# A change to a kernel

A Trainium2 kernel in raw Bass. Each change is traced through the code before it is run; then its result is given, and at the end why.

## The inputs

From the reference program:

~~~python
D_MODEL = 1024
BATCH = 1
SEQ = 128
DEPTH = 2
DEC_BATCH = 1
DEC_SEQ = 256
PAST_LEN = 128
GRID_W = 64
N_MIXERS = 2
N_HYENA_LAYERS = (DEPTH + 1) // 2
N_ATTN_LAYERS = DEPTH // 2
SHORT_CONV = 3
FILTER_HIDDEN = 64
N_BANDS = 16
POS_EMB_DIM = 1 + 2 * N_BANDS
DECAY_TARGET = 1e-2
FAST_DECAY_PCT = 0.3
SLOW_DECAY_PCT = 1.5
N_HEADS = 16
HEAD_DIM = D_MODEL // N_HEADS
WIN_ROWS = 8
WIN_COLS = 16
Q_BLOCK = 128
N_GROUPS = 4
EXPERTS_PER_GROUP = 4
N_EXPERTS = N_GROUPS * EXPERTS_PER_GROUP
TOP_K = 2
D_EXPERT = 512
DEEPNORM_ALPHA = (2 * DEPTH) ** 0.25
DEEPNORM_BETA = (8 * DEPTH) ** -0.25
LN_EPS = 1e-5
kernel_name = 'hybrid_hyena_natten_hmoe_diffusion_step'
~~~

The reference program's inputs, by name, type and shape:

~~~text
x_prompt: float32 [1, 128, 1024]
x_sample: float32 [1, 256, 1024]
cache_k: float32 [1, 1, 16, 128, 64]
cache_v: float32 [1, 1, 16, 128, 64]
c: float32 [1, 1024]
c_ctx: float32 [1024]
w_ada: float32 [2, 1024, 6144]
b_ada: float32 [2, 6144]
ln_g: float32 [2, 2, 1024]
ln_b: float32 [2, 2, 1024]
hy_w_in: float32 [1, 1024, 3072]
hy_b_in: float32 [1, 3072]
hy_conv_w: float32 [1, 3, 3072]
hy_conv_b: float32 [1, 3072]
hy_f_w1: float32 [1, 33, 64]
hy_f_b1: float32 [1, 64]
hy_f_w2: float32 [1, 64, 64]
hy_f_b2: float32 [1, 64]
hy_f_w3: float32 [1, 64, 2048]
hy_f_freq: float32 [1, 64]
hy_decay: float32 [1, 2048]
hy_d: float32 [1, 1024]
hy_w_out: float32 [1, 1024, 1024]
hy_b_out: float32 [1, 1024]
na_w_qkv: float32 [1, 1024, 3072]
na_b_qkv: float32 [1, 3072]
na_rpb: float32 [1, 16, 15, 31]
na_w_out: float32 [1, 1024, 1024]
na_b_out: float32 [1, 1024]
moe_w_group: float32 [2, 1024, 4]
moe_b_group: float32 [2, 4]
moe_w_expert: float32 [2, 1024, 16]
moe_b_expert: float32 [2, 16]
moe_w_up: float32 [2, 16, 1024, 1024]
moe_w_down: float32 [2, 16, 512, 1024]
~~~

## The kernel

This version passes the check below. Parts that the changes do not touch are left out, as marked.

~~~python
import math
from contextlib import ExitStack
import numpy as np
import concourse.bass as bass
from concourse import mybir
D = 1024
KT = D // 128
PROMPT, SAMPLE = 128, 256
TOK = PROMPT + SAMPLE
TT = TOK // 128
COND = [0, 1, 1]
DEPTH = 2
# ... lines 13 to 15 left out
PAIRS = HEADS // 2
# ... lines 17 to 24 left out
PAD = TOK + 3
# ... lines 26 to 28 left out
RING = 6
EXTRA = 5
ADA_W, IN_W, OUT_W, QKV_W = 12, 6, 2, 6
MOE_W = 3 * EXPERTS
COND_SEG = [("cond0", 0, 0, 1), ("cond1", 0, 1, 1), ("cond2", 0, 2, 2), ("cond3", 0, 11, 1),
            ("cond4", 1, 0, 1), ("cond5", 1, 1, 1), ("cond6", 1, 2, 1), ("cond7", 1, 3, 1)]
DOTS = [[4, 5, 6, 7, 8, 9, 10], [4, 5, 6, 7, 8, 9, 10, 11]]
DOT_ROWS = [4 * len(pieces) for pieces in DOTS]
# ... lines 37 to 42 left out
W_AT, W_SLOT, W_COUNT, W_PREV = {}, [], [], []
def place_weights():
    free, held, last, loads = list(range(RING)), [], {}, {}
    for name in LOAD_ORDER:
        n = PIECES.get(name, 1)
        W_AT[name] = len(W_SLOT)
# ... lines 49 to 66 left out
def ending(l):
    return [(f"out{l}_00", 1), (f"out{l}_01", 1), (f"out{l}_10", 1), (f"xf{l}_0", 2), (f"out{l}_11", 1), (f"logit{l}_0", 1), (f"tok{l}_0", 2),
            (f"out{l}_20", 1), (f"xf{l}_1", 2), (f"out{l}_21", 1), (f"logit{l}_1", 1), (f"tok{l}_1", 2),
            (f"gf{l}", 1), (f"xf{l}_2", 2), (f"logit{l}_2", 1), (f"tok{l}_2", 2), (f"rank{l}", 1)]
G_AT = {}
# ... lines 72 to 81 stand in the diff
def bank_of(g):
    shift = 0
    for first, fixed, bank in (("out0_00", "xf0_2", 4), ("xm1_0", "xm1_0", 0), ("out1_00", "xf1_2", 4)):
        if g >= G_AT[first]:
            shift = bank - G_AT[fixed] % 8
    return (g + shift) % 8
def ada_row(n):
    return 0 if n == 0 else 2 * n - 1
def ada_col(n, count):
    return min(2 * n + 2, 2 * count - 1)
V_ADA, V_CC, V_CS, V_BQK = 0, 96, 104, 112
V_BIN, V_CW, V_CB = 128, 152, 224
V_LNG, V_LNB = 248, 280
V_COLS = 312
# ... lines 96 to 160 left out
def build(nc, A, y_prompt, y_sample, new_k, new_v):
# ... lines 162 to 164 left out
    AX = mybir.AxisListType.X
    ctx = ExitStack()
    with ctx:
        origin = (nc.sbuf_base + 31) // 32 * 32
        def at(name, shape, offset, dt=f32):
            return nc.alloc_sbuf_tensor_at(name, shape, dt, offset=origin + offset)
        RA = RING * 16384
# ... lines 172 to 174 left out
        RM = RK + 24576
        RS = RM + 15872
# ... lines 177 to 181 left out
        uT = at("uT", [128, KT, PAD], RA + 12288)
# ... lines 183 to 194 left out
        x0T = at("x0T", [128, KT, PAD], RX0)
        dabs = at("dabs", [128, 2 * D], RX0)
        ones = at("ones", [1, 128], RS + 12288)
        mh2 = at("mh2", [128, TOK], RX0 + 8192)
        qT = at("qT", [128, KT, TOK], RX0)
        tok = at("tok", [128, TT, D], RTOK)
        fw3 = at("fw3", [128, D], RTOK)
# ... lines 202 to 207 stand in the diff
        rows = at("rows", [128, 2, D], RK)
        row_beta = at("row_beta", [128, D], RA + 12288)
        rows_moe = at("rows_moe", [128, 3, D], RK + 8192)
        PT = at("PT", [128, 2, 2, 384], RK)
# ... lines 212 to 215 left out
        P = at("P", [128, 3, 2, 384], RM + 4096)
# ... lines 217 to 246 left out
        ohT = at("ohT", [128, TT, 128], RM + 10496)
# ... lines 248 to 253 left out
        arow_at = [at("arow0", [128, 2, 512], RS + 12288 + 4096), at("arow1", [128, 2, 512], RS + 12288)]
# ... lines 255 to 260 left out
        yg = at("yg", [128, 2, 256], o + 6144)
        skip = at("skip", [128, D], o); o += 8192
        first = at("first", [128, V_COLS + 136], o); o += 4 * V_COLS + 544
        VT, ident, cols = first[:, 0:V_COLS], first[:, V_COLS:V_COLS + 128], first[:, V_COLS + 128:V_COLS + 136]
        mod = [at(f"mod{l}", [128, 48, 2], o + 384 * l) for l in range(2)]; o += 768
        scond = at("scond", [128, KT, 32], o); o += 1024
        cond_sum = at("cond_sum", [128, 2], o); o += 32
# ... lines 268 to 274 left out
        ps = [ctx.enter_context(nc.psum_tensor(f"bank{i}", [128, 512], f32)) for i in range(8)]
        def sem(name):
            return ctx.enter_context(nc.semaphore(name))
        w_loaded = [sem(f"w_loaded{r}") for r in range(RING + EXTRA)]
        expert_done = [sem(f"expert_done{l}") for l in range(DEPTH)]
        group_ready = sem("group_ready")
        evacuated = [sem(f"evacuated{b}") for b in range(8)]
        first_in, x_in, filt_in, rows_in, rows_moe_in, moe_in, att_in, dft_in = (
            sem(n) for n in ("first_in", "x_in", "filt_in", "rows_in", "rows_moe_in", "moe_in", "att_in", "dft_in"))
        scond_ready, mod_ready, scond_zero = sem("scond_ready"), sem("mod_ready"), sem("scond_zero")
        cond_sum_ready = sem("cond_sum_ready")
        sb_ready, dot_done = sem("sb_ready"), sem("dot_done")
        ones_ready, in0_half, row_ready = sem("ones_ready"), sem("in0_half"), sem("row_ready")
# ... lines 288 to 293 stand in the diff
        guards_ready, z_ready, z_used, u_ready, Y_ready = (
            sem(n) for n in ("guards_ready", "z_ready", "z_used", "u_ready", "Y_ready"))
        var_ready, sd_ready, mean_ready, norm_done, ln_done, dve_step = (
            sem(n) for n in ("var_ready", "sd_ready", "mean_ready", "norm_done", "ln_done", "dve_step"))
        ex_ready, ex_done, M_ready, nb_ready, idx_ready = (
            sem(n) for n in ("ex_ready", "ex_done", "M_ready", "nb_ready", "idx_ready"))
        s_ready, max_ready, p_ready, rden_ready, t_ready, pv_done, o_evac, bias_in, pad_ready = (
            sem(n) for n in ("s_ready", "max_ready", "p_ready", "rden_ready", "t_ready", "pv_done", "o_evac",
                             "bias_in", "pad_ready"))
        pt_ready = [sem(f"pt_ready{i}") for i in range(2)]
        scaled = [sem(f"scaled{i}") for i in range(2)]
        bias_in = [sem(f"bias_in{i}") for i in range(3)]
        kv_out = sem("kv_out")
        spread_ready, spread_evac, wk_ready, acc_ready, eye_ready, eps_ready = (
            sem(n) for n in ("spread_ready", "spread_evac", "wk_ready", "acc_ready", "eye_ready", "eps_ready"))
        y_out = sem("y_out")
        slots_cleared = [sem(f"slots_cleared{l}") for l in range(DEPTH)]
        slots = [nc.dram_tensor(f"slots{l}", [(MAX_BLOCKS + 4) * SLOT_TOK, D], f32).ap() for l in range(DEPTH)]
        moe_sems = []
        for l in range(DEPTH):
            moe_sems.append({n: sem(f"{n}{l}") for n in (
                "oh_pair", "oh_moved", "oh_ready", "gathered", "xgs_ready", "idx_i_ready", "slots_filled", "x_added", "rows0_in", "rows1_in", "xgT_ready", "up_ready", "sa_ready",
                "he_ready", "heT_ready", "y_ready", "ysb_ready", "yg_ready", "ohk_ready", "ohT_ready", "srow_ready", "combined")})
# ... lines 317 to 327 stand in the diff
        def cond_rows(l):
            return ring[W_SLOT[W_AT[f"sb{l}"]]]
        def wait_weights(eng, i):
            eng.wait_ge(w_loaded[W_SLOT[i]], 16 * W_COUNT[i])
        def wait_group(eng, g):
            eng.wait_ge(group_ready, g + 1)
        def wait_evacuated(eng, g):
            eng.wait_ge(evacuated[g % 8], g // 8 + 1)
        def wait_all_evacuated(eng, end):
            for g in range(end - 8, end):
                wait_evacuated(eng, g)
        @block.sync
        def _(sp):
# ... lines 341 to 353 left out
            def wait_slot_free(i):
# ... lines 355 to 369 left out
                sp.wait_ge(group_ready, last_group(j) + 1)
# ... lines 371 to 381 left out
            def experts(l):
# ... lines 383 to 395 left out
                for i in range(MOE_W):
# ... lines 397 to 403 left out
                    elif i == RING and l == 0:
                        for j in range(KT):
                            wait_evacuated(sp, G_AT["inv"] + j)
                    elif i == RING or i == RING + 1:
                        sp.wait_ge(group_ready, G_AT[f"out{l}_21"] + 1)
                        if l == 1:
                            sp.wait_ge(kv_out, 32)
                    elif i == RING + 2:
                        sp.wait_ge(group_ready, G_AT[f"tok{l}_2"] + 2)
# ... lines 413 to 425 left out
            def cond(k):
                seg, l, n0, count = COND_SEG[k]
                for n in range(count):
                    load(W_AT[seg] + n, A["w_ada"][l][:, (n0 + n) * 512:(n0 + n + 1) * 512], 8)
            def load_named(name):
                kind, _, n = name.partition("_")
# ... lines 432 to 489 left out
        def _(pool):
# ... lines 491 to 499 left out
            nc.gpsimd.memset(zt[:], 0.0).then_inc(guards_ready, 1)
            nc.gpsimd.memset(acc[:], 0.0).then_inc(guards_ready, 1)
# ... lines 502 to 504 left out
            pool.wait_ge(group_ready, G_AT["in_0"] + 4)
# ... lines 506 to 513 left out
            def load_rows(l, bias):
                row_to_all(rows[:, 0, :], bias, D).then_inc(rows_in, 16)
# ... lines 516 to 518 left out
            def moe_side(l):
# ... lines 520 to 526 left out
                nc.gpsimd.memset(yg[:], 0.0).then_inc(S["yg_ready"], 2)
                nc.gpsimd.memset(ohT[:], 0.0).then_inc(S["ohT_ready"], 1)
                for t in range(TT):
                    for h in range(2):
                        wait_evacuated(pool, G_AT[f"tok{l}_{t}"] + h)
# ... lines 532 to 539 left out
                pool.wait_ge(evacuated[G_AT[f"gf{l}"] % 8], G_AT[f"gf{l}"] // 8 + 1)
                total = whole_pairs(pool.value_load(NBi[0:1, 32:33], min_val=EXPERTS, max_val=MAX_BLOCKS))
                with pool.Fori(0, total - 1) as g:
                    pool.wait_ge(S["ysb_ready"], g + 1)
                    for c in range(2):
                        nc.gpsimd.tensor_tensor(yg[:, c, :], ysb[:], gate_s[:, c, :], ALU.mult).then_inc(S["yg_ready"], 1)
            pool.wait_ge(Y_ready, 3)
            load_rows(0, A["hy_b_out"])
            pool.wait_ge(group_ready, G_AT["inv"] + KT)
# ... lines 549 to 569 left out
        def _(pe):
            def bank(g):
                if g >= 8:
                    wait_evacuated(pe, g - 8)
                return ps[bank_of(g)]
            def mm(out, lhsT, rhs, first=True, last=True):
                return nc.tensor.matmul(out, lhsT, rhs, start=first, stop=last)
            def cond(name, l, n0, count):
                for n in range(count + 1):
                    if n < count:
                        i = W_AT[name] + n
                        out = bank(G_AT[name] + ada_row(n))
                        wait_weights(pe, i)
                        w = w_view(i, 8, 512)
                        for k in range(KT):
                            q = slice(32 * (k % 4), 32 * (k % 4) + 32)
                            last = mm(out[q, :], scond[:, k, :], w[:, k, :], k < 4, k >= 4)
                        last.then_inc(group_ready, 1)
                    if n >= 1:
                        out = bank(G_AT[name] + ada_col(n - 1, count))
                        wait_evacuated(pe, G_AT[name] + ada_row(n - 1))
                        for f in range(4):
# ... lines 592 to 597 stand in the diff
                        g = G_AT[name] + 2 * (c - conds[0]) + h
                        out = bank(g)
                        for j in range(4):
                            col = mod[l][:, first_col + 4 * h + j, c:c + 1]
                            last = mm(out[:, j * 128:(j + 1) * 128], col.to_broadcast([128, 128]), ident[:])
                        last.then_inc(group_ready, 1)
            def transpose_tiles(name, src, count):
                for j in range(count):
                    out = bank(G_AT[name] + j)
                    for t in range(TT):
                        last = nc.tensor.transpose(out[:, t * 128:(t + 1) * 128], src[:, t, j * 128:(j + 1) * 128], ident[:])
                    last.then_inc(group_ready, 1)
            def turn_tile(name, src, t):
                for h in range(2):
# ... lines 612 to 614 left out
                    last.then_inc(group_ready, 1)
            def x_block(j, t):
                return x[:, t, j * 128:(j + 1) * 128]
            def to_tokens(name, src):
                for t in range(TT):
                    for h in range(2):
# ... lines 621 to 623 left out
                        last.then_inc(group_ready, 1)
            pe.wait_ge(mlp_in, 16)
            mm(bank(G_AT["mlp0"])[0:FH, 0:TOK], fw1, feat).then_inc(group_ready, 1)
            pe.wait_ge(row_ready, 1)
            pe.wait_ge(ones_ready, 1)
            for c in range(4):
                mm(bank(G_AT["decay"] + c)[:, :], ones[:], dabs[0:1, 512 * c:512 * c + 512]).then_inc(group_ready, 1)
            pe.wait_ge(mh_ready, 1)
            mm(bank(G_AT["mlp1"])[:, 0:TOK], fw2, mh1[:]).then_inc(group_ready, 1)
# ... lines 633 to 637 left out
            for t in range(TT):
                for h in range(2):
                    for d in range(2):
                        f = slice(d * FH, (d + 1) * FH)
                        mm(bank(G_AT[f"filt{t}"] + 2 * h + d)[:, :], mh2[f, t * 128:(t + 1) * 128],
                           fw3[f, h * 512:(h + 1) * 512]).then_inc(group_ready, 1)
# ... lines 644 to 649 left out
            def spectrum_into(out, q, h, cos_src, sin_src):
                cs = slice(h * 512, (h + 1) * 512)
                for r, src in enumerate((cos_src, sin_src)):
                    if q == 0:
                        last = mm(out[r][:, :], (Cp, Sp)[r], src[:, 0, cs])
                    else:
                        for k in range(2):
                            last = mm(out[r][:, :], (Cs, Ss)[r][:, k, (q - 1) * 128:q * 128], src[:, 1 + k, cs],
                                      k == 0, k == 1)
# ... lines 659 to 665 stand in the diff
                if s == 0:
                    pe.wait_ge(in0_half, 16)
# ... lines 668 to 673 stand in the diff
                                last.then_inc(group_ready, 1)
                else:
                    wait_weights(pe, i)
                for f in range(4 if s > 0 else 0):
                    out = bank(G_AT[f"in_{s}"] + f)
                    for k in range(KT):
                        last = mm(out[:, 0:TOK], w[:, k, f * 128:(f + 1) * 128], hT0[:, k, :], k == 0, k == KT - 1)
                    last.then_inc(group_ready, 1)
                if s == 0:
                    pe.wait_ge(dft_in, 32)
                    for q in range(3):
# ... lines 685 to 700 stand in the diff
                out = bank(G_AT["inv"] + j)
                js = slice(j * 128, (j + 1) * 128)
                mm(out[:, 0:128], Y[:, 0, 0, js], Cpi, True, False)
                mm(out[:, 0:128], Y[:, 0, 1, js], Spi, False, True)
                n = 0
                for q in range(2):
                    for r in range(2):
                        last = mm(out[:, 128:TOK], Y[:, 1 + q, r, js], (Ci, Si)[r][:, q, :], n == 0, n == 3)
                        n += 1
                last.then_inc(group_ready, 1)
# ... lines 711 to 713 left out
            def project_out(l, src):
                def half(t, h):
# ... lines 716 to 721 left out
                    last.then_inc(group_ready, 1)
                def turn(t):
                    for h in range(2):
# ... lines 725 to 728 left out
                        last.then_inc(group_ready, 1)
                def logits(t):
                    out = bank(G_AT[f"logit{l}_{t}"])
                    for h in range(2):
                        wait_evacuated(pe, G_AT[f"xf{l}_{t}"] + h)
                        for k in range(4 * h, 4 * h + 4):
                            last = mm(out[:, 0:20], hT[:, k, t * 128:(t + 1) * 128], wr[:, k, :], k == 0, k == KT - 1)
                    last.then_inc(group_ready, 1)
# ... lines 737 to 758 left out
                last.then_inc(group_ready, 1)
# ... lines 760 to 762 left out
            def moe(l):
# ... lines 764 to 781 left out
                last.then_inc(group_ready, 1)
# ... lines 783 to 793 left out
                def gather(n):
                    for t in range(TT):
                        for j in range(4):
                            last = mm(ps[1 - n // 2][32 * j:32 * j + 32, 0:256], hot[n % 2][:, t, :], tok[:, t, 256 * j:256 * j + 256],
                                      t == 0, t == TT - 1)
                    last.then_inc(S["gathered"], 1)
                def combine(done, end=False):
                    for r in range(TT):
                        if r == 2:
# ... lines 803 to 809 stand in the diff
                    return last
                def groups_of(e):
                    return pe.value_load(NBi[0:1, bass.ds(e, 1)], min_val=1, max_val=MAX_NB)
                def expert(e, nb, base):
# ... lines 814 to 817 left out
                    wup = [w_view(i0 + c, 4, 1024) for c in range(2)]
# ... lines 819 to 842 left out
                    mm(ps[0][0:2, 0:2], ident[:, 0:2], ident[:, 0:2]).then_inc(expert_done[l], 1)
# ... lines 844 to 884 left out
            for s in range(4):
# ... lines 886 to 888 left out
                for f in range(4):
# ... lines 890 to 892 left out
                    last.then_inc(group_ready, 1)
            for h in range(2):
# ... lines 895 to 897 left out
                for t in range(TT):
# ... lines 899 to 901 left out
                    last.then_inc(group_ready, 1)
            for h in range(2):
# ... lines 904 to 906 left out
                last.then_inc(group_ready, 1)
# ... lines 908 to 965 left out
        def _(act):
            act.wait_ge(first_in, 16)
            act.wait_ge(scond_zero, 1)
            nc.scalar.activation(scond[:, :, 0:2].rearrange("p k c -> p c k"),
                                 VT[:, V_CC:V_CC + 16].rearrange("p (c k) -> p c k", c=2), ACT.Silu).then_inc(scond_ready, 1)
            def cond(name, l, n0, count):
                for n in range(count + 1):
                    if n < count:
                        g = G_AT[name] + ada_row(n)
                        wait_group(act, g)
                        nc.scalar.activation(arow_at[l][:, (n0 + n) % 2, :], ps[bank_of(g)][:, :], ACT.Copy
                                             ).then_inc(evacuated[g % 8], 1)
                    if n >= 1:
                        g = G_AT[name] + ada_col(n - 1, count)
                        f = 4 * (n0 + n - 1)
# ... lines 981 to 986 stand in the diff
            nc.scalar.activation(mh1[:], marg[0:FH, :], ACT.Sin).then_inc(mh_ready, 1)
            for c in range(4):
                wait_evacuated(act, G_AT["decay"] + c)
            decays(0)
# ... lines 991 to 993 left out
            cond(*COND_SEG[0])
# ... lines 995 to 997 left out
            def condition_rows(l):
                wait_weights(act, W_AT[f"sb{l}"])
                both = cond_rows(l)[:, 0:2 * D]
                nc.scalar.activation(both, both, ACT.Silu).then_inc(sb_ready, 1)
            def spectrum_sin(q):
                for h in range(2):
                    g = G_AT[f"filtK{q}"] + 2 * h + 1
                    wait_group(act, g)
                    nc.scalar.activation(K[:, q, 1, h * 512:(h + 1) * 512], ps[bank_of(g)][:, :], ACT.Copy).then_inc(evacuated[g % 8], 1)
            def modulate_odd(name, l, shift, scale, dst=hT):
                for j in range(1, KT, 2):
                    g = G_AT[name] + j
                    wait_group(act, g)
                    for c, (a, b) in enumerate(((0, PROMPT), (PROMPT, TOK))):
                        last = nc.scalar.activation(dst[:, j, a:b], ps[bank_of(g)][:, a:b], ACT.Identity,
                                                    bias=mod[l][:, shift + j, c:c + 1], scale=mod[l][:, scale + j, c:c + 1])
                    last.then_inc(evacuated[g % 8], 1)
            act.wait_ge(mod_ready, 1)
            act.wait_ge(taps_ready, 3)
# ... lines 1017 to 1022 stand in the diff
                if n >= 2:
                    act.wait_ge(z_used, n - 1)
                for a, b, at_ in SEQ_AT:
# ... lines 1026 to 1048 stand in the diff
            def deviation(n, t):
                act.wait_ge(var_ready, TT * n + t + 1)
                nc.scalar.activation(sd[:, 0, t:t + 1], mv[:, t, 1:2], ACT.Sqrt, bias=credit[:, 7:8]).then_inc(sd_ready, 1)
            def center_tile(n, t):
                act.wait_ge(mean_ready, TT * n + t + 1)
                spans = [(x[:, t, hs], hs) for hs in (slice(0, 512), slice(512, 1024))] if n % 2 == 0 else acc_spans(t)
                for i, (src, cs) in enumerate(spans):
                    ins = nc.scalar.activation(x[:, t, cs], src, ACT.Identity, bias=sd[:, 2, t:t + 1], scale=sd[:, 0, t:t + 1])
                    if len(spans) == 2 or i % 2 == 1:
                        ins.then_inc(norm_done, 1)
            def modulate_upper(name, l, shift, scale, t):
# ... lines 1060 to 1062 left out
                for j in range(4):
                    last = nc.scalar.activation(hT[:, 4 + j, t * 128:(t + 1) * 128], ps[bank_of(g)][:, j * 128:(j + 1) * 128], ACT.Identity,
                                                bias=mod[l][:, shift + 4 + j, c:c + 1], scale=mod[l][:, scale + 4 + j, c:c + 1])
                last.then_inc(evacuated[g % 8], 1)
            def rows_of(l, t):
                for h in range(2):
                    g = G_AT[f"tok{l}_{t}"] + h
                    wait_group(act, g)
                    nc.scalar.activation(tok[:, t, :].rearrange("a (j m p) -> a m j p", j=4, m=KT)[:, 4 * h:4 * h + 4, :, :],
                                         ps[bank_of(g)][:, :].rearrange("a (m j p) -> a m j p", m=4, j=4), ACT.Copy
                                         ).then_inc(evacuated[g % 8], 1)
            def moe(l):
# ... lines 1075 to 1084 left out
                nc.scalar.activation(gate_s[:].rearrange("p c n -> p (c n)"), ps[bank_of(g)][:, :], ACT.Copy).then_inc(evacuated[g % 8], 1)
                nc.scalar.activation(eye_alpha[:], ident[:], ACT.Copy, scale=ALPHA).then_inc(eye_ready, 1)
# ... lines 1087 to 1091 left out
                for k in range(2):
                    nc.scalar.activation(wk_all[:, k, :], ps[6 + k][:, 0:TOK], ACT.Copy).then_inc(spread_evac, 1)
                act.wait_ge(spread_ready, 2 * l + 2)
                nc.scalar.activation(pos_all[:, 1, :], ps[7][:, 0:TOK], ACT.Copy).then_inc(spread_evac, 1)
                for n in (1, 2):
                    act.wait_ge(S["gathered"], n + 1)
                    nc.scalar.activation(group_row[n % 2][:], ps[2 - n][:, 0:256], ACT.Copy).then_inc(S["xgs_ready"], 1)
# ... lines 1099 to 1106 left out
                def result(g):
                    act.wait_ge(S["y_ready"], g + 1)
                    act.wait_ge(S["yg_ready"], g * 2 + 2)
                    nc.scalar.activation(ysb[:], ps[1][:, 0:256], ACT.Copy).then_inc(S["ysb_ready"], 1)
# ... lines 1111 to 1141 left out
                nc.scalar.activation(sd[:, 1, 0:1], credit[:, 7:8], ACT.Copy).then_inc(rows_landed, 1)
# ... lines 1143 to 1146 left out
            for j in range(KT):
                g = G_AT["qk"] + KT + j
                wait_group(act, g)
                nc.scalar.activation(kT[:, j, :], ps[bank_of(g)][:, 0:TOK], ACT.Identity,
                                     bias=VT[:, V_BQK + KT + j:V_BQK + KT + j + 1]).then_inc(evacuated[g % 8], 1)
# ... lines 1152 to 1155 left out
            for h in range(2):
                g = G_AT["kctx"] + h
                wait_group(act, g)
                nc.scalar.activation(kst[:, h * 512:(h + 1) * 512], ps[bank_of(g)][:, :], ACT.Copy).then_inc(evacuated[g % 8], 1)
# ... lines 1160 to 1164 left out
            def exponentials(u):
                for i in range(2):
                    m = slice(2 * u + i, 2 * u + i + 1)
                    act.wait_ge(max_ready, 2 * u + i + 1)
                    if u < PAIRS:
                        if u >= 3 and i == 0:
                            act.wait_ge(t_ready, u - 2)
                        ins = nc.scalar.activation(P[:, u % 3, i, 0:128], ps[2 * (u % 2) + i][:, 0:128], ACT.Exp,
                                                   bias=nmax[:, m], accum_out=den[:, m])
                    else:
                        ins = nc.scalar.activation(P[:, u % 3, i, :], P[:, u % 3, i, :], ACT.Exp, bias=nmax[:, m],
                                                   scale=-1.0, accum_out=den[:, m])
                    ins.then_inc(p_ready, 1)
            def turned(u):
# ... lines 1179 to 1182 left out
                nc.scalar.activation(PT[:, u % 2, 0, 0:n], ps[4][:, 0:n], ACT.Copy).then_inc(pt_ready[0], 1)
# ... lines 1184 to 1192 left out
        def _(dve):
            v = nc.vector
            steps = [0]
            def link(ins):
                steps[0] += 1
                ins.then_inc(dve_step, 1)
                dve.wait_ge(dve_step, steps[0])
            v.memset(scond[:], 0.0).then_inc(scond_zero, 1)
            v.memset(credit[:, 7:8], LN_EPS).then_inc(eps_ready, 1)
            v.memset(ones[:], 1.0).then_inc(ones_ready, 1)
            dve.wait_ge(first_in, 16)
            v.tensor_reduce(cond_sum[:], ident[:].rearrange("p (j m) -> p m j", m=32)[:, 0:2, :], AX, ALU.add
# ... lines 1205 to 1212 stand in the diff
                for a in (8, 32):
                    if first <= a < to:
                        link(v.tensor_scalar_add(mod[l][:, a:a + 8, :], mod[l][:, a:a + 8, :], 1.0))
                        if (l, a) != (0, 8):
                            norm = 8 * (2 * l if a == 32 else 2 * l - 1)
                            ln_g, ln_b = (VT[:, at_ + norm:at_ + norm + 8].unsqueeze(2).to_broadcast([128, 8, 2]) for at_ in (V_LNG, V_LNB))
                            link(v.tensor_tensor(fold[:], mod[l][:, a:a + 8, :], ln_b, ALU.mult))
                            link(v.tensor_tensor(mod[l][:, a - 8:a, :], mod[l][:, a - 8:a, :], fold[:], ALU.add))
                            link(v.tensor_tensor(mod[l][:, a:a + 8, :], mod[l][:, a:a + 8, :], ln_g, ALU.mult))
            def dot_row(l, r):
                p, q = divmod(r, 4)
                n = DOTS[l][p]
                i = W_AT[f"dot{l}_{n}"]
                if r == 0:
                    dve.wait_ge(sb_ready, l + 1)
                if q == 0:
                    wait_weights(dve, i)
                scratch = cond_rows(l)[:, 2 * D:3 * D]
                for c in range(2):
                    ins = v.tensor_tensor_reduce(scratch, w_view(i, 4, D)[:, q, :], cond_rows(l)[:, c * D:(c + 1) * D], 1.0, 0.0,
                                                 ALU.mult, ALU.add, mod[l][:, 4 * n + q, c:c + 1])
                    if q == 3 and c == 1:
                        ins.then_inc(dot_done, 1)
                        dve.wait_ge(dot_done, l * len(DOTS[0]) + p + 1)
                    else:
                        link(ins)
# ... lines 1239 to 1247 left out
            for n in range(2):
# ... lines 1249 to 1252 left out
                v.tensor_scalar(arg, ps[bank_of(g)][p, 0:TOK], fcol[p, n:n + 1], fcol[p, 2:3], ALU.add, ALU.mult
                                ).then_inc(evacuated[g % 8], 1)
# ... lines 1255 to 1260 left out
                if n == 0:
                    for c in range(4):
                        g = G_AT["decay"] + c
                        wait_group(dve, g)
                        v.tensor_copy(dabs[:, 512 * c:512 * c + 512], ps[bank_of(g)][:, :]).then_inc(evacuated[g % 8], 1)
            for t in range(TT):
                dve.wait_ge(decay_ready, t + 1)
                for h in range(2):
# ... lines 1269 to 1273 left out
                    for d in range(2):
                        wait_group(dve, g + d)
                        v.tensor_tensor(ftmp[n % 2][:, d, :], ps[bank_of(g + d)][:, :],
                                        decay[:, t, d * D + h * 512:d * D + (h + 1) * 512], ALU.mult
                                        ).then_inc(evacuated[(g + d) % 8], 1)
# ... lines 1279 to 1281 left out
                    link(v.scalar_tensor_tensor(out=hsum[:, t, hs], in0=ftmp[n % 2][:, 1, :], scalar=cols[:, 3 + t:4 + t],
                                                in1=ftmp[n % 2][:, 0, :], op0=ALU.mult, op1=ALU.add))
                v.memset(credit[:, 2:3], 0.0).then_inc(taps_ready, 1)
            dve.wait_ge(taps_ready, 3)
            def spectrum_cos(q):
                dve.wait_ge(dft_in, 32)
                for h in range(2):
                    g = G_AT[f"filtK{q}"] + 2 * h
# ... lines 1290 to 1296 stand in the diff
                    g = G_AT[name] + n
                    wait_group(dve, g)
                    v.tensor_copy(gate[:, n // 2, (n % 2) * 512:(n % 2 + 1) * 512], ps[bank_of(g)][:, :]).then_inc(evacuated[g % 8], 1)
            def modulate_even(name, l, shift, scale, dst=hT):
                for j in range(0, KT, 2):
                    g = G_AT[name] + j
                    wait_group(dve, g)
                    for c, (a, b) in enumerate(((0, PROMPT), (PROMPT, TOK))):
                        last = v.tensor_scalar(dst[:, j, a:b], ps[bank_of(g)][:, a:b], mod[l][:, scale + j, c:c + 1],
                                               mod[l][:, shift + j, c:c + 1], ALU.mult, ALU.add)
                    last.then_inc(evacuated[g % 8], 1)
            dve.wait_ge(mod_ready, 1)
            dve.wait_ge(hdif_ready, 6)
            modulate_even("xm0", 0, 0, 8, hT0)
            dve.wait_ge(guards_ready, 2)
# ... lines 1312 to 1322 stand in the diff
                v.scalar_tensor_tensor(out=dst, in0=z[:, 2:2 + W], scalar=tap[2], in1=a[:, 1:1 + W],
                                       op0=ALU.mult, op1=ALU.add).then_inc(z_used, 1)
                dve.wait_ge(z_used, n + 1)
                if n == 3:
                    for q in range(3):
# ... lines 1328 to 1341 stand in the diff
                gc = G_AT[f"dft{n}"]
                wait_group(dve, gc)
                wait_group(dve, gc + 1)
                uc, us = ps[gc % 8], ps[(gc + 1) % 8]
                if n >= 2:
# ... lines 1347 to 1349 left out
                v.tensor_tensor(Y[:, q, 1, hs], uc[:, :], K[:, q, 1, hs], ALU.mult).then_inc(evacuated[gc % 8], 1)
                dve.wait_ge(evacuated[gc % 8], gc // 8 + 1)
                v.tensor_tensor(ytmp[n % 2][:, 1, :], us[:, :], K[:, q, 0, hs], ALU.mult).then_inc(evacuated[(gc + 1) % 8], 1)
                wait_evacuated(dve, gc + 1)
                if h == 0:
                    v.memset(credit[:, 5:6], 0.0).then_inc(tmp_ready, 1)
                    v.tensor_tensor(Y[:, q, 1, hs], Y[:, q, 1, hs], ytmp[n % 2][:, 1, :], ALU.add).then_inc(Y_ready, 1)
# ... lines 1357 to 1364 stand in the diff
                g = G_AT["inv"] + j
                wait_group(dve, g)
                for a, b, at_ in SEQ_AT:
                    last = v.tensor_tensor(yT[:, j, a:b], ps[bank_of(g)][:, a:b], x0T[:, j, at_:at_ + b - a], ALU.mult)
                last.then_inc(evacuated[g % 8], 1)
            gates("gm0")
# ... lines 1371 to 1380 left out
            def affine_b(t, beta):
                v.tensor_tensor(x[:, t, :], x[:, t, :], beta, ALU.add).then_inc(ln_done, 1)
            def modulate_lower(name, l, shift, scale, t, half=0):
# ... lines 1384 to 1390 left out
                last.then_inc(evacuated[g % 8], 1)
            def add_logits(l, t):
# ... lines 1393 to 1395 left out
                ins = v.tensor_tensor(Lg[:, t, :], ps[bank_of(g)][:, 0:20], br[:], ALU.add)
                ins.then_inc(evacuated[g % 8], 1)
                dve.wait_ge(evacuated[g % 8], g // 8 + 1)
            def residual(l):
# ... lines 1400 to 1410 left out
                def add_projection(t):
                    for h in range(OUT_W):
# ... lines 1413 to 1415 left out
                        v.tensor_tensor(tmp[:, h, :], ps[bank_of(g)][:, :], gate[:, COND[t], hs], ALU.mult).then_inc(evacuated[g % 8], 1)
# ... lines 1417 to 1421 left out
                for t in range(TT):
# ... lines 1423 to 1426 left out
                    wait_group(dve, G_AT[f"xf{l}_{t}"] + 1)
# ... lines 1428 to 1437 left out
            def moe(l):
# ... lines 1439 to 1457 left out
                v.tensor_tensor(Msel[:, 0:TT, :], M12[:, 0:TT, :], M12[:, TT:2 * TT, :], ALU.add).then_inc(M_ready, 1)
# ... lines 1459 to 1477 left out
                v.scalar_tensor_tensor(out=pos[:], in0=nbase[:, 16:32].unsqueeze(1).to_broadcast([128, TT, 16]),
                                       scalar=float(SLOT_TOK), in1=rk, op0=ALU.mult, op1=ALU.add).then_inc(evacuated[g % 8], 1)
# ... lines 1480 to 1588 left out
            def maximum(u):
                dve.wait_ge(s_ready, u + 1)
                for i in range(2):
                    S, m = ps[2 * (u % 2) + i], nmax[:, 2 * u + i:2 * u + i + 1]
                    if u < PAIRS:
                        ins = v.reduce_max(m, S[:, 0:PROMPT], AX, negate=True)
                    else:
# ... lines 1596 to 1599 left out
                        ins = v.tensor_tensor_reduce(P[:, u % 3, i, :], S[:, 0:384], bm[:, (u - PAIRS) % 3, i, :], -1.0, 3.0e38,
# ... lines 1601 to 1665 left out
~~~

## The check

Each version is built for the chip and then run in the instruction-level simulator with its race detector on. The run must end, and the outputs must be finite and agree with the reference within bounds. A version can fail by a data race, a semaphore race, a deadlock, NaN or inf, wrong values, a read of memory that it has not written, or a refusal by the build. The simulator fills memory that was never written with NaN and refuses most reads of bytes that still belong to an earlier tile. The race detector takes semaphore waits and drains, with what follows from them, as order. Queue order serves between TensorE's matmuls and transposes, except in the row-tile case below; on another engine it does not order a compute instruction's write after an earlier compute instruction's read, whatever the distance. It also counts as data races, when nothing orders them, two engines on one PSUM bank and 32-partition quadrant, reads included; two matmuls from different row tiles of one tiling mode into one bank and quadrant; and two Pool instructions in which different Q7 cores both read or both write the same 16 partitions, the cores being counted from each operand's start partition. A wait on an engine's compute instruction covers its earlier compute instructions. Most reads of SBUF or PSUM bytes last written under another tensor's name are refused, padding included.

## Change 1, to the kernel above

~~~diff
--- before.py
+++ after.py
@@ -72,10 +72,11 @@
 _at = 0
 for _name, _n in [("mlp0", 1), ("decay", 4), ("mlp1", 1), ("filt0", 4), ("cond0", 2), ("filt1", 4), ("cond1", 2), ("filt2", 4), ("cond2", 4),
                   ("xm0", 8),
-                  *[p for s in range(IN_W) for p in ((f"in_{s}", 4), *([(f"filtK{q}", 4) for q in range(3)] if s == 0 else []),
-                                                     *([(f"cond{s - 1}", 2)] if s >= 4 else []))],
-                  ("ut", 6), ("dft0", 2), ("dft1", 2), ("cond5", 2), ("dft2", 2), ("dft3", 2), ("cond6", 2),
-                  ("dft4", 2), ("dft5", 2), ("cond7", 2), ("inv", 8), ("gm0", 4), *ending(0),
+                  *[p for s in range(IN_W) for p in ((f"in_{s}", 4), *([(f"filtK{q}", 4) for q in range(3)] if s == 0 else []))
+                    if s < 5],
+                  ("cond3", 1), ("in_5", 4), ("cond3_sum", 1), ("cond4", 1),
+                  ("ut", 6), ("cond4_sum", 1), ("dft0", 2), ("dft1", 2), ("cond5", 1), ("dft2", 2), ("cond5_sum", 1), ("dft3", 2), ("cond6", 1),
+                  ("dft4", 2), ("cond6_sum", 1), ("cond7", 1), ("dft5", 2), ("cond7_sum", 1), ("inv", 8), ("gm0", 4), *ending(0),
                   ("xm1_0", 2), ("xm1_1", 2), ("xm1_2", 2), ("qk", 16), ("v", 6), ("kctx", 2), ("gm1a", 2), ("gm1b", 2), *ending(1)]:
     G_AT[_name] = _at
     _at += _n
@@ -202,6 +203,15 @@
         ftmp = [at("ftmp0", [128, 2, 512], RTOK + 8192), at("ftmp1", [128, 2, 512], RM + 10240)]
         zt = at("zt", [128, 2, PAD + 1], RM + 10240)
         acc = at("acc", [128, PAD + 1], RM + 10240 + 2 * (PAD + 1) * 4)
+        acc_odd = at("acc_odd", [128, PAD + 1], RA)
+        def acc_at(n):
+            return acc_odd[:] if n % 2 == 1 and n > 4 else acc[:]
+        def acc_before(n):
+            if n == 0:
+                return None
+            if n <= 4:
+                return n - 1
+            return n - 2 if n != 5 else None
         yT = at("yT", [128, KT, TOK], RK + 12288)
         decay = at("decay", [128, 3, 2 * D], RK)
         K = at("K", [128, 3, 2, D], RK)
@@ -288,6 +298,7 @@
         rows_landed = sem("rows_landed")
         marg_ready, mh_ready, decay_ready, taps_ready = (
             sem(n) for n in ("marg_ready", "mh_ready", "decay_ready", "taps_ready"))
+        tap_ready = sem("tap_ready")
         mlp_in, dabs_in, hdif_ready = sem("mlp_in"), sem("dabs_in"), sem("hdif_ready")
         tmp_ready, Y_moved = sem("tmp_ready"), sem("Y_moved")
         ftmp_ready, hsum_ready = sem("ftmp_ready"), sem("hsum_ready")
@@ -317,11 +328,11 @@
         block = ctx.enter_context(nc.Block())
         def whole_pairs(total):
             return (total >> 1) * 2 + 1
-        def acc_at(t, o):
+        def bank_at(t, o):
             return ps[2 + o][:, 256 * t:256 * t + 256] if t < 2 else ps[6 + o // 2][:, 256 * (o % 2):256 * (o % 2) + 256]
         def acc_spans(t):
             if t < 2:
-                return [(acc_at(t, o), slice(256 * o, 256 * o + 256)) for o in range(4)]
+                return [(bank_at(t, o), slice(256 * o, 256 * o + 256)) for o in range(4)]
             return [(ps[6 + h][:, :], slice(512 * h, 512 * h + 512)) for h in range(2)]
         def w_view(i, k, n):
             return ring[W_SLOT[i]][:, :].rearrange("p (k n) -> p k n", k=k)
@@ -592,6 +603,23 @@
                             last = mm(out[:, 2 * f:2 * f + 2],
                                       arow_at[l][:, (n0 + n - 1) % 2, f * 128:(f + 1) * 128], cond_sum[:])
                         last.then_inc(group_ready, 1)
+            def cond_rows_of(k):
+                name, l, n0, _ = COND_SEG[k]
+                i = W_AT[name]
+                out = bank(G_AT[name])
+                wait_weights(pe, i)
+                w = w_view(i, 8, 512)
+                for j in range(KT):
+                    q = slice(32 * (j % 4), 32 * (j % 4) + 32)
+                    last = mm(out[q, :], scond[:, j, :], w[:, j, :], j < 4, j >= 4)
+                last.then_inc(group_ready, 1)
+            def cond_sum_of(k):
+                name, l, n0, _ = COND_SEG[k]
+                out = bank(G_AT[f"{name}_sum"])
+                wait_evacuated(pe, G_AT[name])
+                for f in range(4):
+                    last = mm(out[:, 2 * f:2 * f + 2], arow_at[l][:, n0 % 2, f * 128:(f + 1) * 128], cond_sum[:])
+                last.then_inc(group_ready, 1)
             def gates(name, l, first_col, conds=(0, 1)):
                 for c in conds:
                     for h in range(2):
@@ -659,7 +687,6 @@
                     last.then_inc(group_ready, 1)
             pe.wait_ge(x_in, 32)
             transpose_tiles("xm0", x, KT)
-            wait_all_evacuated(pe, G_AT["xm0"] + KT)
             for s in range(IN_W):
                 i = W_AT[f"in_{s}"]
                 w = w_view(i, 8, 512)
@@ -668,6 +695,7 @@
                     for k in range(KT):
                         if k == KT // 2:
                             wait_weights(pe, i)
+                        wait_evacuated(pe, G_AT["xm0"] + k)
                         for f in range(4):
                             last = mm(bank(G_AT["in_0"] + f)[:, 0:TOK], w[:, k, f * 128:(f + 1) * 128], hT0[:, k, :], k == 0, k == KT - 1)
                             if k == KT - 1:
@@ -685,16 +713,26 @@
                         for h in range(2):
                             out = [bank(G_AT[f"filtK{q}"] + 2 * h + r) for r in range(2)]
                             spectrum_into(out, q, h, hsum, hdif)
-                if s >= 4:
-                    cond(*COND_SEG[s - 1])
-            pe.wait_ge(u_ready, 1)
+                if s == 4:
+                    cond_rows_of(3)
+            cond_sum_of(3)
+            cond_rows_of(4)
+            pe.wait_ge(u_ready, KT)
             to_tokens("ut", lambda j, t: uT[:, j, TILE_AT[t]:TILE_AT[t] + 128])
-            wait_all_evacuated(pe, G_AT["dft0"])
+            cond_sum_of(4)
+            for n in range(6):
+                wait_evacuated(pe, G_AT["ut"] + n)
             for n in range(6):
                 out = [bank(G_AT[f"dft{n}"] + r) for r in range(2)]
                 spectrum_into(out, n // 2, n % 2, tok, tok)
-                if n % 2 == 1:
-                    cond(*COND_SEG[5 + n // 2])
+                if n in (1, 3):
+                    cond_rows_of(5 + n // 2)
+                elif n == 2:
+                    cond_sum_of(5)
+                elif n == 4:
+                    cond_sum_of(6)
+                    cond_rows_of(7)
+            cond_sum_of(7)
             pe.wait_ge(Y_ready, 3)
             pe.wait_ge(Y_moved, 9)
             for j in range(KT):
@@ -803,7 +841,7 @@
                             pe.wait_ge(S["combined"], done)
                         for o in range(4):
                             t = ((2, 0, 1), (0, 1, 2))[o % 2][r]
-                            last = mm(acc_at(t, o), ohT[32 * o:32 * o + 32, t, :], yg[32 * o:32 * o + 32, COND[t], :], False,
+                            last = mm(bank_at(t, o), ohT[32 * o:32 * o + 32, t, :], yg[32 * o:32 * o + 32, COND[t], :], False,
                                       end and r + o % 2 >= 2)
                         if r == 0:
                             last.then_inc(S["combined"], 1)
@@ -981,6 +1019,17 @@
                         wait_group(act, g)
                         nc.scalar.activation(mod[l][:, f:f + 4, :].rearrange("p f c -> p (f c)"), ps[bank_of(g)][:, 0:8],
                                              ACT.Copy).then_inc(evacuated[g % 8], 1)
+            def cond_rows_copied(k):
+                name, l, n0, _ = COND_SEG[k]
+                g = G_AT[name]
+                wait_group(act, g)
+                nc.scalar.activation(arow_at[l][:, n0 % 2, :], ps[bank_of(g)][:, :], ACT.Copy).then_inc(evacuated[g % 8], 1)
+            def cond_sum_copied(k):
+                name, l, n0, _ = COND_SEG[k]
+                g = G_AT[f"{name}_sum"]
+                wait_group(act, g)
+                nc.scalar.activation(mod[l][:, 4 * n0:4 * n0 + 4, :].rearrange("p f c -> p (f c)"), ps[bank_of(g)][:, 0:8],
+                                     ACT.Copy).then_inc(evacuated[g % 8], 1)
             def decays(t):
                 nc.scalar.activation(decay[:, t, :], dabs[:], ACT.Exp, scale=cols[:, t:t + 1]).then_inc(decay_ready, 1)
             act.wait_ge(marg_ready, 1)
@@ -1017,6 +1066,15 @@
             act.wait_ge(hdif_ready, 6)
             modulate_odd("xm0", 0, 0, 8, hT0)
             act.wait_ge(guards_ready, 2)
+            def middle_tap(n):
+                wait_evacuated(act, G_AT[f"in_{n // 4}"] + n % 4)
+                before = acc_before(n)
+                if before is not None and before < 2 * KT:
+                    act.wait_ge(z_used, before + 1)
+                elif before is not None:
+                    act.wait_ge(u_ready, before - 2 * KT + 1)
+                nc.scalar.activation(acc_at(n)[:, 1:PAD - 1], zt[:, n % 2, 1:PAD - 1], ACT.Identity,
+                                     bias=VT[:, V_CB + n:V_CB + n + 1], scale=VT[:, V_CW + 24 + n:V_CW + 24 + n + 1]).then_inc(tap_ready, 1)
             for n in range(24):
                 g = G_AT[f"in_{n // 4}"] + n % 4
                 wait_group(act, g)
@@ -1026,23 +1084,28 @@
                     last = nc.scalar.activation(zt[:, n % 2, at_:at_ + b - a], ps[bank_of(g)][:, a:b], ACT.Identity,
                                                 bias=VT[:, V_BIN + n:V_BIN + n + 1])
                 last.then_inc(evacuated[g % 8], 1)
+                middle_tap(n)
                 if n == 3:
                     act.wait_ge(taps_ready, 3)
                     for q in range(3):
                         spectrum_sin(q)
                 if n == 2:
                     condition_rows(0)
-                if n % 4 == 3 and n > 16:
-                    cond(*COND_SEG[n // 4 - 1])
+                if n == 19:
+                    cond_rows_copied(3)
+            cond_sum_copied(3)
+            cond_rows_copied(4)
             act.wait_ge(z_used, 24)
-            act.wait_ge(u_ready, 1)
+            act.wait_ge(u_ready, KT)
             for n in range(6):
                 g = G_AT["ut"] + n
                 wait_group(act, g)
                 nc.scalar.activation(tok[:, n // 2, (n % 2) * 512:(n % 2 + 1) * 512], ps[bank_of(g)][:, :], ACT.Copy
                                      ).then_inc(evacuated[g % 8], 1)
+            cond_sum_copied(4)
             for k in (5, 6, 7):
-                cond(*COND_SEG[k])
+                cond_rows_copied(k)
+                cond_sum_copied(k)
             def normalize(n, t):
                 deviation(n, t)
                 center_tile(n, t)
@@ -1205,8 +1268,7 @@
                             ).then_inc(cond_sum_ready, 1)
             def cond_done(l, first, to, seg):
                 if seg is not None:
-                    name, _, _, count = seg
-                    wait_all_evacuated(dve, G_AT[name] + 2 * count)
+                    wait_all_evacuated(dve, seg)
                 link(v.tensor_tensor(mod[l][:, first:to, :], mod[l][:, first:to, :],
                                      VT[:, V_ADA + 48 * l + first:V_ADA + 48 * l + to].unsqueeze(2
                                      ).to_broadcast([128, to - first, 2]), ALU.add))
@@ -1290,7 +1352,7 @@
                     hs = slice(h * 512, (h + 1) * 512)
                     wait_group(dve, g)
                     v.tensor_tensor(K[:, q, 0, hs], ps[bank_of(g)][:, :], skip[:, hs], ALU.add).then_inc(evacuated[g % 8], 1)
-            cond_done(0, 0, 16, COND_SEG[2])
+            cond_done(0, 0, 16, G_AT["cond2"] + 4)
             v.memset(credit[:, 3:4], 0.0).then_inc(mod_ready, 1)
             def gates(name):
                 for n in range(4):
@@ -1312,11 +1374,10 @@
             for n in range(24):
                 g = G_AT[f"in_{n // 4}"] + n % 4
                 part, j = divmod(n, KT)
-                wait_evacuated(dve, g)
-                z, a = zt[:, n % 2, :], acc[:]
+                dve.wait_ge(tap_ready, n + 1)
+                z, a = zt[:, n % 2, :], acc_at(n)
                 W = PAD - 2
                 tap = [VT[:, V_CW + 24 * i + n:V_CW + 24 * i + n + 1] for i in range(3)]
-                link(v.tensor_scalar(a[:, 1:1 + W], z[:, 1:1 + W], tap[1], VT[:, V_CB + n:V_CB + n + 1], ALU.mult, ALU.add))
                 link(v.scalar_tensor_tensor(out=a[:, 1:1 + W], in0=z[:, 0:W], scalar=tap[0], in1=a[:, 1:1 + W],
                                             op0=ALU.mult, op1=ALU.add))
                 dst = (x0T[:, j, 1:1 + W], uT[:, j, 1:1 + W], a[:, 1:1 + W])[part]
@@ -1328,14 +1389,12 @@
                         spectrum_cos(q)
                     wait_group(dve, G_AT["filtK2"] + 3)
                 if part == 2:
-                    ins = v.tensor_tensor(uT[:, j, 1:1 + W], uT[:, j, 1:1 + W], a[:, 1:1 + W], ALU.mult)
-                    if j == KT - 1:
-                        ins.then_inc(u_ready, 1)
-                    else:
-                        link(ins)
-                if n >= 3:
-                    for r in range(DOT_ROWS[0] * (n - 3) // 21, DOT_ROWS[0] * (n - 2) // 21):
+                    v.tensor_tensor(uT[:, j, 1:1 + W], uT[:, j, 1:1 + W], a[:, 1:1 + W], ALU.mult).then_inc(u_ready, 1)
+                if 3 <= n < 22:
+                    for r in range((DOT_ROWS[0] - 3) * (n - 3) // 19, (DOT_ROWS[0] - 3) * (n - 2) // 19):
                         dot_row(0, r)
+            for r in range(DOT_ROWS[0] - 3, DOT_ROWS[0]):
+                dot_row(0, r)
             for n in range(6):
                 q, h = divmod(n, 2)
                 hs = slice(h * 512, (h + 1) * 512)
@@ -1357,8 +1416,8 @@
                     dve.wait_ge(Y_ready, q + 1)
                 else:
                     v.memset(credit[:, 5:6], 0.0).then_inc(tmp_ready, 1)
-            cond_done(0, 16, 48, COND_SEG[3])
-            cond_done(1, 0, 16, COND_SEG[7])
+            cond_done(0, 16, 48, G_AT["cond7_sum"] + 1)
+            cond_done(1, 0, 16, None)
             v.memset(credit[:, 4:5], 0.0).then_inc(mod_ready, 1)
             dve.wait_ge(mod_ready, 2)
             for j in range(KT):
~~~

### Trace

1. Hunks in order.
 - G_AT: cond3 to cond7 are split into a rows group and a `_sum` group, interleaved with in_5, ut and dft.
 - SBUF: new `acc_odd` at RA (388*4 = 1552 B), with `acc_at(n)` and `acc_before(n)`.
 - Semaphore `tap_ready`. The PSUM helper `acc_at(t, o)` becomes `bank_at`.
 - PE: `cond_rows_of`, `cond_sum_of`; the full xm0 wait becomes one wait per k; u_ready is waited at 8; the dft waits change.
 - ACT: `cond_rows_copied`, `cond_sum_copied`, `middle_tap`; new order of evacuations.
 - DVE: the middle tap is removed; tap_ready replaces the evacuated wait; u_ready counts 8; dot rows are redistributed; `cond_done` takes a group end.

2. Group numbers. mlp0 0, decay 1-4, mlp1 5, filt0 6, cond0 10, filt1 12, cond1 16, filt2 18, cond2 22-25, xm0 26-33, in_0 34-37, filtK 38-49, in_1 50, in_2 54, in_3 58, in_4 62-65. Then cond3 66, in_5 67-70, cond3_sum 71, cond4 72, ut 73-78, cond4_sum 79, dft0 80, dft1 82, cond5 84, dft2 85, cond5_sum 87, dft3 88, cond6 90, dft4 91, cond6_sum 93, cond7 94, dft5 95-96, cond7_sum 97, inv 98. The old table also put inv at 98, so later banks stay. `group_ready` needs PE to issue in this order. PE issues in_4, rows 3, in_5, sum 3, rows 4, ut, sum 4, dft0, dft1, rows 5, dft2, sum 5, dft3, rows 6, dft4, sum 6, rows 7, dft5, sum 7. Every position agrees.

3. Does a bank wait form a cycle? bank(66) needs 58 (ACT n=12); 67-70 need 59-62; 71 needs 63 and `wait_evacuated(pe, G_AT[name])` on 66, which ACT copies at n=19 after 65. 72 needs 64. ut 73-78 need 65-70, 79 needs 71. dft2 (85, 86) needs 77, 78; 87 needs 79 and 84; 88, 89 need 80, 81 from DVE; 90-92 need 82-84; 93 needs 85 and 90; 94 needs 86; 95, 96 need 87, 88; 97 needs 89 and 94. ACT copies 66, 71, 72, ut, 79, 84, 87, 90, 93, 94, 97 in that order. No wait points forward.

4. dft5 straddles banks 7 and 0. DVE takes `ps[gc % 8], ps[(gc + 1) % 8]` = ps[7], ps[0], and evacuates under the same residues; PE uses bank_of(95)=7, bank_of(96)=0, shift 0 below out0_00. Correct.

5. arow slots. cond3 has l=0, n0=11: arow0 slot 1. cond4, 5, 6, 7 use arow1 slots 0, 1, 0, 1. Could cond6 overwrite slot 0 before sum 4 reads it? ACT waits for group 90, and sum 4 is group 79; a wait on a PE instruction covers earlier ones. cond7 waits 94, slot 1 was read in 87. The `ones` bytes under arow1 were last read in decay, far below 72. Each sum reads only the half just written, after its evacuation wait.

6. xm0 wait. For k=0 the bank(34..37) calls need 26-29 evacuated, and `wait_evacuated(pe, G_AT["xm0"] + k)` precedes each read of hT0[:, k, :]. The increment sits on the second of two writes of a j. By k=7 all eight are waited, so in_1 onward is covered as well.

7. tok before dft. The old wait covered 72-79; now 73-78 are waited explicitly. All of tok is written by those six copies. Group 79 only concerns bank 7, which bank(87) waits for.

8. middle_tap RAW. ACT waits its own evacuated count for tile n, whose increment is on the last zt write and covers the first. It reads zt 1:386; guards were zeroed by Pool and `guards_ready` 2 is waited. It writes acc 1:386; DVE reads `a[:, 1:1 + W]`, W=385, the same range, so no stale bytes under another name. Bias V_CB+n and scale V_CW+24+n equal the removed tap[1] operands: [128,1] pointers in SBUF, which the Trainium skill's ScalarE page allows.

9. acc WAR. n=0: no user but the memset. n=1..4: z_used >= n. n=5: first acc_odd. n=6: before=4, z_used >= 5. n=7: before 5, z_used >= 6. n=17: before 15, z_used >= 16. n=18: before 16, u_ready >= 1. n=23: before 21, u_ready >= 6. In part 2 the last reader of `a` is the uT product, which carries u_ready; in parts 0 and 1 it is the z_used instruction. Each is the right completion.

10. zt WAR on ACT. Queue order does not order tile n's zt write after middle_tap(n-2)'s read. Chain: middle_tap(n-2) increments tap_ready to n-1, DVE waits that before incrementing z_used to n-1, ACT waits `z_used, n - 1`. Closed. DVE's reads of zt come after tap_ready, which covers earlier ACT writes.

11. acc_odd at RA. Who owns RA until n=5? The tensors at RA are in left-out lines. uT starts at RA+12288, so 1552 B cannot reach it. At n=5 ACT has waited group 51, past filtK2 (49), so every PE read of hsum and hdif is done, whichever lies there. Were hT0 there, in_2 would clash; its placement is not printed. The `n > 4` guard would be meaningless for hT0 and matches the filter arrays, which supports but does not prove it.

12. Deadlock at n=3: ACT finishes middle_tap(3) before spectrum_sin, so DVE gets tap_ready 4 and reaches spectrum_cos; PE's bank(46) needs 38 from it. No circle. ACT n=2 copies sb rows after its tap, also free.

13. Dot rows. 25*(n-3)//19 gives rows 0..24 through n=21, then 25-27. Piece starts (rows 4, 8, 12, 16, 20, 24) fall at n=6, 9, 12, 15, 18, 21, the same tiles as with 28/21. Piece ends move from 5, 8, 11, 14, 17, 20, 23 to 6, 9, 12, 15, 18, 21 and after the loop. Could a weight load wait for a piece that now ends too late? Only in_3, needed for tile 12, against piece 2, which moved from 11 to 12. That requires in_3's load to be queued behind piece 2's release; LOAD_ORDER is left out, and with six ring slots such close reuse is unlikely. cond4 is needed only after the convolutions, when DVE runs to row 27 without needing it.

14. u_ready now counts 8, and both printed waits use KT. DVE's products touch separate j rows and each waits z_used n+1 for `a`; removing the link leaves no unguarded DVE reader. Unseen waits on u_ready cannot be judged.

15. cond_done. The first use is the same end, 26. The second waits 90-97; 97 is ACT's last, covering the mod[0] 44:48 copy of group 71 and all mod[1] 0:16 copies, so `None` is safe for the next call. Dot columns 16-43 are DVE's, with dot_done or link waits. PE reaches 97 without anything after the dft loop on DVE.

16. Rename: the printed uses in acc_spans and combine both take bank_at, and center_tile goes through acc_spans.

17. No printed fault. The riskiest new access is the acc_odd write over RA at n=5, closed for the filter arrays by the wait on group 51; the residual doubt is the unprinted occupant of RA and the load order. The forecast is a pass.

Verdict before the run: it passes the check (chance of passing: 82 in 100).

### Result

The version passed the check. It also gave the right result on a Trainium2 chip.

## Why change 1 passed

A near version failed with a data race:

~~~text
RaceCondition: Single-core race (core 0)
WRITE(acc_83) without proper synchronization with prior op READ(acc_83) which is DVE instruction #170, but this WRITE is only synchronized with DVE instructions through #169.
Prior Instruction I-7984 : DVE TensorTensor wait:S[z_used]>=17 out=[dt.float32@uT_62_set+1:[[3096, 128], [1, 385]]] in=[dt.float32@uT_62_set+1:[[3096, 128], [1, 385]], dt.float32@acc_83_set+1:[[388, 128], [1, 385]]] op=AluOpType.mult  update:S[dve_step]++1
[cut]
~~~

From that version to this one:

~~~diff
--- before.py
+++ after.py
@@ -718,5 +718,5 @@
             cond_sum_of(3)
             cond_rows_of(4)
-            pe.wait_ge(u_ready, 1)
+            pe.wait_ge(u_ready, KT)
             to_tokens("ut", lambda j, t: uT[:, j, TILE_AT[t]:TILE_AT[t] + 128])
             cond_sum_of(4)
@@ -1070,6 +1070,8 @@
                 wait_evacuated(act, G_AT[f"in_{n // 4}"] + n % 4)
                 before = acc_before(n)
-                if before is not None:
+                if before is not None and before < 2 * KT:
                     act.wait_ge(z_used, before + 1)
+                elif before is not None:
+                    act.wait_ge(u_ready, before - 2 * KT + 1)
                 nc.scalar.activation(acc_at(n)[:, 1:PAD - 1], zt[:, n % 2, 1:PAD - 1], ACT.Identity,
                                      bias=VT[:, V_CB + n:V_CB + n + 1], scale=VT[:, V_CW + 24 + n:V_CW + 24 + n + 1]).then_inc(tap_ready, 1)
@@ -1095,5 +1097,5 @@
             cond_rows_copied(4)
             act.wait_ge(z_used, 24)
-            act.wait_ge(u_ready, 1)
+            act.wait_ge(u_ready, KT)
             for n in range(6):
                 g = G_AT["ut"] + n
@@ -1388,9 +1390,5 @@
                     wait_group(dve, G_AT["filtK2"] + 3)
                 if part == 2:
-                    ins = v.tensor_tensor(uT[:, j, 1:1 + W], uT[:, j, 1:1 + W], a[:, 1:1 + W], ALU.mult)
-                    if j == KT - 1:
-                        ins.then_inc(u_ready, 1)
-                    else:
-                        link(ins)
+                    v.tensor_tensor(uT[:, j, 1:1 + W], uT[:, j, 1:1 + W], a[:, 1:1 + W], ALU.mult).then_inc(u_ready, 1)
                 if 3 <= n < 22:
                     for r in range((DOT_ROWS[0] - 3) * (n - 3) // 19, (DOT_ROWS[0] - 3) * (n - 2) // 19):
~~~

The delicate place is the reuse of `acc` once ScalarE writes the middle tap. In part 2 (n = 16 to 23) the last reader of `a` is the product into `uT`, not the instruction that increments `z_used`. `middle_tap(18)` has `acc_before(18)` = 16, and here waits `act.wait_ge(u_ready, before - 2 * KT + 1)`, that is u_ready >= 1, which the product of tile 16 raises. Tile 23 waits u_ready >= 6.

In the near version that tap waited `z_used` >= 17. The message's prior reader is a DVE TensorTensor with `wait:S[z_used]>=17`, reading `acc_83` and writing `uT_62`: the product of n = 16. The write was ordered only through DVE #169, and the product is #170. The writer is not named in what is printed; it is likely `middle_tap(18)`. The product's `update:S[dve_step]++1` from `link` held back DVE, but no printed ScalarE line waits on it.

The rule, from the check's text and the message: a write needs a wait that covers the last read of the other engine. Before the change the tap ran on DVE behind that `link`, which protected it. Because all eight products now increment `u_ready`, the TensorE wait before the `ut` groups must be KT; a wait of 1 would admit transposes of unfinished `uT` (not run). The ScalarE wait is raised with it, though its `wait_group` on each `ut` group already follows the TensorE wait.

The trace in hindsight. The forecast was right. Step 9 decided it: it named the product as last reader of `a` in part 2 and ran n = 18 (u_ready >= 1) and n = 23 (u_ready >= 6). Step 12 says "ACT n=2 copies sb rows"; `condition_rows` applies `ACT.Silu` in place. Step 14 says "both printed waits use KT"; a third printed wait on `u_ready`, the one in `middle_tap` that step 9 had read, does not. Its finding that no cycle forms stands. The other numbers recount correctly, among them groups 66 to 98, the dot rows and the piece ends. Step 11, on what lies at RA, and step 13, on the load order, rested on left-out lines and a guess. The pass settles for the simulator that neither gives a race or a deadlock; the chip run gave the right result.

To carry over. When a step of a chain moves to another engine and reuses its buffer, find the last reader of that buffer in each branch of the loop, and check that the new writer's wait covers that reader: it counts, directly or through a chain of waits as in step 10, that reader's own increment or that of a later compute instruction or drain on the same engine, not only an earlier instruction's. If a semaphore then counts every trip, raise its other waits to the full count.
